# A change to a kernel

A Trainium2 kernel in raw Bass. Each change is traced through the code before it is run; then its result is given, and at the end why.

## The inputs

From the reference program:

~~~python
D_MODEL = 1024
BATCH = 1
SEQ = 256
DEPTH = 2
HEAD_DIM = 64
EPS = 1e-6
SWA_Q_HEADS = 8
SWA_KV_HEADS = 2
SWA_GROUP = SWA_Q_HEADS // SWA_KV_HEADS
WINDOW = 128
BLOCK = 128
SWA_WIDTH = SWA_Q_HEADS * HEAD_DIM
KV_WIDTH = SWA_KV_HEADS * HEAD_DIM
SSM_WIDTH = D_MODEL // 2
SSM_GROUP_CH = 16
SSM_GROUPS = SSM_WIDTH // SSM_GROUP_CH
SSM_STATE = 64
DT_MIN = 0.001
DT_MAX = 0.1
EVEN_IN = SWA_WIDTH + 2 * KV_WIDTH + SSM_WIDTH
EVEN_MIX = SWA_WIDTH + SSM_WIDTH
SB_HEADS = D_MODEL // HEAD_DIM
SB_WIDTH = SB_HEADS * HEAD_DIM
SB_BLOCK = 128
D_FF = -(-8 * D_MODEL // (3 * 256)) * 256
N_EVEN = (DEPTH + 1) // 2
N_ODD = DEPTH // 2
DEPTH_2 = 1
GLA_HEADS = 4
GLA_DK = 64
GLA_DV = 128
GLA_LOWRANK = 16
GLA_TAU = 16.0
GLA_CHUNK = 64
MOBA_HEADS = 8
MOBA_DH = 64
MOBA_BLOCK = 256
MOBA_TOPK = 3
MOBA_QCHUNK = 128
REL_BUCKETS = 32
REL_MAX_DIST = 128
MEM_LEN = 256
MEM_HEADS = 4
MEM_DH = 128
N_GROUPS = 4
EXPERTS_PER_GROUP = 8
N_EXPERTS = N_GROUPS * EXPERTS_PER_GROUP
def setup_inputs(seed=0):
    out = dict(first_inputs(seed))
    for name, value in second_inputs(seed + 1).items():
        if name != "x":
            out[name + "_2"] = value
    return out
def setup_inputs(seed=0):
    import zlib
    import numpy as np
    out = dict(_drawn_inputs(seed))
    spreads = {}
    factors = {'even_norm': 3.682,
     'q_norm': 5.761,
     'k_norm': 8.0,
     'sinks': 4.31,
     'ssm_a_re': 56.502,
     'ssm_c_im': 2.692,
     'ssm_b_glu': 8.0,
     'odd_norm': 2.729,
     'g_mem_2': 8.0,
     'g_mix_2': 3.109,
     'b_alpha_2': 3.601,
     'g_gla_head_2': 3.69,
     'g_cross_2': 8.0,
     'b_router_group_2': 28.896,
     'b_router_expert_2': 57.288,
     'g_final_2': 8.057,
     'g_moe_2': 8.0,
     'w_router_group_2': 2.77,
     'w_router_expert_2': 2.835}
    for name, (base, spread) in spreads.items():
        noise = np.random.default_rng([zlib.crc32(name.encode()), seed]).standard_normal(out[name].shape)
        drawn = base * np.exp(spread * noise) if base else spread * noise
        out[name] = __import__('jax').numpy.asarray(drawn.astype(out[name].dtype))
    for name, factor in factors.items():
        out[name] = (out[name] * factor).astype(out[name].dtype)
    return out
~~~

## The kernel

This version passes the check below. Parts that the changes do not touch are left out, as marked.

~~~python
from contextlib import ExitStack
import math
import numpy as np
import concourse.bass as bass
from concourse import mybir
F32 = mybir.dt.float32
F32R = mybir.dt.float32r
I32 = mybir.dt.int32
U32 = mybir.dt.uint32
ALU = mybir.AluOpType
ACT = mybir.ActivationFunctionType
AX = mybir.AxisListType
P = 128
T = 256
# ... lines 15 to 22 left out
CHUNKS = T // CHUNK
D_FF = 2816
REL_BUCKETS, REL_MAX_DIST = 32, 128
GLA_HEADS, GLA_CHUNK, GLA_TAU = 4, 64, 16.0
MOBA_HEADS = 8
MEM_HEADS = 4
N_GROUPS, PER_GROUP, N_EXPERTS, D_EXPERT = 4, 8, 32, 512
OFF_QG, OFF_KG, OFF_VG, OFF_RG, OFF_ALR = 0, 256, 512, 1024, 1536
OFF_QM, OFF_KM, OFF_VM, OFF_ZG, OFF_ZM = 1552, 2064, 2576, 3088, 4112
SLABS = 12
RING = 6
HI_SLABS = 4
PIECE = 2048
UNIT = 256
FFN_UNITS = D_FF // UNIT
LOOP_UNITS = 4
LOOP_PIECES = 3 * LOOP_UNITS
SLOTS = 32
TEAM = P // SLOTS
TEAMS = N_EXPERTS // TEAM
TEAM_PIECES = TEAM * 6
EXTRA = 10
EXPERT_SLAB = (7, 2, 3, 6, 4, 5, 10, 11, 8, 0, 9, 1)
STREAM = [("u", 2), ("kv", 1), ("q", 2), ("glu", 1), ("even_out_b", 2), ("even_out_a", 2), ("ffn0", 3 * FFN_UNITS),
          ("odd_q0", 2), ("odd_k0", 2), ("odd_v0", 2), ("odd_q1", 2), ("odd_k1", 2), ("odd_v1", 2),
          ("odd_out", 4), ("ffn1", 3 * FFN_UNITS),
          ("g_q", 1), ("g_k", 1), ("g_v", 2), ("g_r", 2), ("m_q", 2), ("m_k", 2), ("m_v", 2),
          ("z", 8), ("proj_g", 2), ("proj_m", 2), ("mix_out", 4),
          ("mem_k", 2), ("c_q", 2), ("mem_v", 2), ("c_out", 2), ("moe", TEAMS * TEAM_PIECES)]
FIRST_PIECE = {}
_n = 0
for _name, _count in STREAM:
    FIRST_PIECE[_name] = _n
    _n += _count
SPLIT_NAMES = (["ffn0"] + [f"odd_{c}{half}" for half in range(2) for c in "qkv"]
               + ["odd_out", "ffn1", "g_q", "g_k", "g_v", "g_r", "m_q", "m_k", "m_v", "z", "proj_g", "proj_m", "mix_out",
                  "mem_k", "c_q", "mem_v", "c_out"])
SPLIT_TILES = ["swa_o", "sb0_o", "sb1_o", "moba_o", "g_oT", "c_o"]
SPLIT_PIECES = [FIRST_PIECE[name] + i for name in SPLIT_NAMES for i in range(dict(STREAM)[name])]
SPLIT_NO = {k: h for h, k in enumerate(SPLIT_PIECES)}
SPLIT_NORMS = (1, 2, 3, 4, 5, 6)
PAIR_BANKS = {("odd_q0", 0): 6, ("odd_q0", 1): 7, ("g_q", 0): 6, ("g_k", 0): 7, ("mem_k", 1): 7, ("c_q", 0): 5, ("c_q", 1): 6, ("router", 0): 5, ("router", 1): 6}
OUT_HI_SLABS = {SLABS - HI_SLABS + SPLIT_NO[FIRST_PIECE["c_out"] + i] % HI_SLABS: i for i in range(2)}
EXPERT_FREE = [None if slab == 7 else FIRST_PIECE["c_q"] + 2 if slab == 6 else
               FIRST_PIECE["c_out"] + OUT_HI_SLABS[slab] + 1 if slab in OUT_HI_SLABS else
               FIRST_PIECE["mem_v"] + 2 if slab >= 8 else
               max(k for k in range(FIRST_PIECE["moe"]) if k % RING == slab) + 1 for slab in EXPERT_SLAB]
VA = ["v", "a"]
ATTENTION = [("_s", ["v"] * 8), ("_pt", VA * 4), ("_o", ["v", "a"])]
def attention_tiles(name):
    return [(name + part, who) for part, who in ATTENTION]
TILE_PLAN = ([("cols", ["v"]), ("norm0", VA * 2), ("u", ["a"] * 2), ("ssm_c", ["v"] * 2), ("kv", ["a"]),
              ("ssm_w", ["a"] * 8), ("q", ["a"]), ("ssm_k", ["a"]), ("q", ["a"]), ("swa_qT", ["a"] * 2), ("swa_kT", ["a"]),
              ("swa_s", ["v"] * 8)]
             + [("glu", ["a"] * 2), ("swa_pt", VA * 4), ("swa_o", ["v"] * 2), ("norm1", ["v"] * 4), ("norm2", ["v"] * 4), ("odd_q0", ["v"] * 2), ("odd_k0", ["v"] * 2), ("sb0_s", ["v"] * 8), ("odd_v0", VA),
                ("odd_q1", ["v"] * 2), ("odd_k1", ["v"] * 2), ("sb0_pt", VA * 4), ("sb0_o", ["v"] * 2), ("sb1_s", ["v"] * 8), ("odd_v1", VA),
# ... lines 79 to 87 stand in the diff
                ("router", ["v"] * 2), ("rank", ["v"])])
TILE_NO, TILE_NAME, TILE_WHO, TILE_COUNT = {}, [], [], {}
for _name, _who in TILE_PLAN:
    for _w in _who:
        _i = TILE_COUNT.get(_name, 0)
        TILE_NO[(_name, _i)] = len(TILE_WHO)
        TILE_COUNT[_name] = _i + 1
        TILE_NAME.append((_name, _i))
        TILE_WHO.append(_w)
ROW_NORM = {0: 0, 1: 8, 2: 16, 3: 24, 4: 32, 6: 40, 7: 48, 5: 56}
ROW_LOADS, MISC_LOADS = 18, 9
RESIDUAL_NO = {"even_out": 0, "ffn0": 1, "odd_out": 2, "ffn1": 3, "mix_out": 4, "c_out": 5, "moe": 6}
ROW_D, ROW_BGLU, ROW_BALPHA, ROW_QN, ROW_KN, ROW_ARE, ROW_AIM, ROW_FINAL, ROWS = 64, 68, 72, 74, 75, 76, 92, 108, 116
ROW_MOE, COLS = ROWS, ROWS + KT
ROUTE_FILLERS = 22, 6
GLU_FILLERS = 56
FILLERS = {}
RAW_NORMS = (1, 2, 3, 4)
RESIDUALS_BEFORE = {1: 1, 2: 2, 3: 3, 4: 4, 6: 5, 7: 6, 8: 7}
def bucket_ranges():
    n = np.arange(T)
    exact = REL_BUCKETS // 2
    nf = np.maximum(n, 1).astype(np.float32)
    large = exact + (np.log(nf / exact) / math.log(REL_MAX_DIST / exact) * (REL_BUCKETS - exact)).astype(np.int32)
    b = np.where(n < exact, n, np.minimum(large, REL_BUCKETS - 1))
    return [(int(k), int(n[b == k].min()), int(n[b == k].max())) for k in np.unique(b)]
class Order:
    def __init__(self, engine, sem):
        self.engine, self.sem, self.count = engine, sem, 0
    def mark(self, instruction):
        self.count += 1
        instruction.then_inc(self.sem, 1)
        return self.count
    def done(self, instruction):
        self.engine.wait_ge(self.sem, self.mark(instruction))
def build(nc, a, out):
    with ExitStack() as ctx:
        def sb(name, shape, dt=F32):
            return ctx.enter_context(nc.sbuf_tensor(name, shape, dt))
        def sb_over(name, shape, first, floats):
            return nc.alloc_sbuf_tensor_at(name, shape, F32R, offset=first + 4 * floats)
        def next_byte():
            return -(-nc.sbuf_base // 32) * 32
        def sem(name):
            return ctx.enter_context(nc.semaphore(name))
        ring_byte = next_byte()
        ring = sb("ring", [P, SLABS, PIECE])
        X = sb("X", [P, 2, D])
        XN = sb("XN", [P, 2, D])
        HT_byte = next_byte()
        HT = sb("HT", [P, KT, T])
        MT_byte = next_byte()
        MT = sb("MT", [P, KT, T])
        ident = sb("ident", [P, P])
        cols = sb("cols", [P, COLS])
        fixed = sb("fixed", [P, 2304])
# ... lines 144 to 207 left out
        m_q, m_k, m_v = at(3072, 4, T), at(4096, 4, T), at(5120, 2, 512)
        g_la, g_b, g_d1, g_d2 = at(6144, 2, T), at(6656, 2, T), at(7168, 2, T), at(7680, 2, T)
        g_x = [at(8192 + 512 * i, 2, T) for i in range(4)]
        g_kl, g_att, g_st, g_o = at(10240, 2, T), at(10752, 2, 4, P), at(11776, 2, 3, P), at(12544, 2, 4, P)
        g_gain = at(13568, 512)
        alrT = at(14080, T)
        S2, PT2 = at(6144, 8, 384), at(9216, 8, 384)
        g_osq = at(14336, 2, 4, P)
        sig = [at(c, 2, T) for c in (15360, 15872, 0, 512, 1024, 1536, 2048, 2560)]
# ... lines 217 to 238 left out
        earlier, ones, slot_no = at(4736, P), at(4864, P), at(4992, TEAM, SLOTS)
# ... lines 240 to 246 left out
        BT = XN[:, :, :].rearrange("p a (h k) -> p (a h) k", k=T)
        ps = ctx.enter_context(nc.psum_tensor("ps", [P, 8, 512], F32))
# ... lines 249 to 258 left out
        bias_stored, bias_loaded = sem("bias_stored"), sem("bias_loaded")
# ... lines 260 to 288 left out
        scored, expd, probs = sem("scores_ready"), sem("exp_ready"), sem("probs_ready")
        gla_y, gla_l, gla_d, gla_e, gla_in = (sem("gla_gate_arg"), sem("gla_log"), sem("gla_decay_args"),
# ... lines 291 to 335 left out
        def wait_all_emptied(eng, name):
            n = TILE_COUNT[name]
            for i in range(max(0, n - 2), n):
                wait_emptied(eng, name, i)
        def over_teams(eng, first, team, lower=None, peel=False):
# ... lines 341 to 359 left out
        ATT = {"moba": 0, "c": 1}
        block = ctx.enter_context(nc.Block())
        @block.sync
        def _(sp):
# ... lines 364 to 497 left out
            for name, off, n in (("g_q", OFF_QG, 1), ("g_k", OFF_KG, 1), ("g_v", OFF_VG, 2), ("g_r", OFF_RG, 2),
                                 ("m_q", OFF_QM, 2), ("m_k", OFF_KM, 2), ("m_v", OFF_VM, 2), ("z", OFF_ZG, 8)):
# ... lines 500 to 513 left out
        def _(pool):
# ... lines 515 to 576 left out
            pool.dma_start(BT, bass.AP(bias_dram.tensor, offset=P - 1, ap=[[383, P], [P * 384, 8], [1, T]]))\
                .then_inc(bias_loaded, 16)
# ... lines 579 to 590 left out
        def _(act):
# ... lines 592 to 624 left out
            def softmax_exp(name, S, heads, spans, scale=1.0):
                act.wait_ge(scored, ATT[name] + 1)
                for k, (c0, c1) in enumerate(spans):
                    for h in range(heads):
                        i = k * heads + h
                        ins = act.activation(S[:, h, c0:c1], S[:, h, c0:c1], ACT.Exp, bias=sm[:, 16 + i:17 + i],
                                             scale=scale, accum_out=sm[:, 32 + i:33 + i])
                return ins
# ... lines 633 to 825 left out
                    act.activation(four(S1, part), four(S1, part), ACT.Exp).then_inc(sb_expd, 1)
                if half == 0:
                    piece_hi_part("odd_v1", 1)
                pt_odd(name, A1, 384)
                for i in range(2):
                    out_hi_part(name + "_o", i, 4 * half + 2 * i)
                if half == 0:
                    for n in (0, 1):
                        piece_hi_part("odd_out", n)
            for n in range(3):
                piece_hi_part("ffn1", n)
            norm_columns_split(3)
            norm_sq(3, X)
            piece_hi_part("ffn1", 3)
            glu(1)
            piece_hi_part("g_q", 0)
            piece_hi_part("g_k", 0)
            piece_hi_part("g_v", 0)
            norm_columns_split(4)
            norm_sq(4, X)
            act.wait_ge(normed, 10)
            def empty_scaled(name, i, dst):
                b = full_tile(act, name, i)
                for tb in range(2):
                    ins = act.activation(dst[:, tb, 256 * i:256 * i + 256], b[:, tb * 256:tb * 256 + 256], ACT.Copy,
                                         scale=ms[:, 26 + tb:27 + tb])
                ins.then_inc(emptied["a"], 1)
            piece_hi_part("g_v", 1)
            piece_hi_part("g_r", 0)
            piece_hi_part("g_r", 1)
            for name, dst, later in (("g_v", g_v, "m_q"), ("g_r", g_r, "m_k")):
                for i in range(2):
                    empty_scaled(name, i, dst)
                    piece_hi_part(later, i)
            wait_emptied(act, "g_r", 1)
            act.activation(at(14336, 2, 512), g_r, ACT.Sigmoid).then_inc(r_sig, 1)
            for later in ("m_v", "z"):
                for i in range(2):
                    piece_hi_part(later, i)
            for i in range(2):
                empty_scaled("m_v", i, m_v)
                piece_hi_part("z", 2 + i)
            act.wait_ge(gla_y, 1)
            o.done(act.activation(g_d1, g_la, ACT.Abs))
            o.done(act.activation(g_d1, g_d1, ACT.Exp, scale=-1.0))
            act.activation(g_d2, g_d1, ACT.Ln, bias=one[:, 0:1]).then_inc(gla_l, 1)
            act.wait_ge(gla_d, 1)
            act.activation(g_x[0], g_d1, ACT.Exp, scale=1.0 / GLA_TAU)
            act.activation(g_x[1], g_d1, ACT.Exp, scale=-1.0 / GLA_TAU)
            act.activation(g_x[2], g_d2, ACT.Exp, scale=1.0 / GLA_TAU)
            act.activation(ssm[:, 21, 0:8], g_b.rearrange("p a (n c) -> p (a n) c", c=GLA_CHUNK)[:, :, GLA_CHUNK - 1],
                           ACT.Exp, scale=1.0 / GLA_TAU)
            act.activation(g_x[3], g_b, ACT.Exp, scale=1.0 / GLA_TAU).then_inc(gla_e, 1)
            def gates(tiles):
                for i in tiles:
                    wait_emptied(act, "z", i)
# ... lines 882 to 895 stand in the diff
                out_hi_part("moba_o", i, 4 + 2 * i)
# ... lines 897 to 903 stand in the diff
            norm_sq(5, mem_raw)
            def merged_hi(i):
                act.wait_ge(summed, i + 1)
                act.activation(HT_hi[:, 2 * i:2 * i + 2, :], HT[:, 2 * i:2 * i + 2, :], ACT.Copy).then_inc(summed_hi, 1)
            piece_hi_part("mix_out", 0)
            piece_hi_part("mix_out", 1)
            merged_hi(0)
            merged_hi(1)
            piece_hi_part("mix_out", 2)
            merged_hi(2)
            merged_hi(3)
            piece_hi_part("mix_out", 3)
            piece_hi_part("mem_k", 0)
            norm_columns_split(5, HTm_hi)
            piece_hi_part("mem_k", 1)
            piece_hi_part("c_q", 0)
            norm_sq(6, X)
            piece_hi_part("c_q", 1)
            empty("mem_k", 1, c_k[:, 2:4, :], 2)
            norm_columns_split(6)
            for i in range(2):
                piece_hi_part("mem_v", i)
            empty("c_q", 1, c_q[:, 2:4, :], 2)
            piece_hi_part("c_out", 0)
            softmax_exp("c", S3, 4, ((0, T), (T, 2 * T)), scale=float(P) ** -0.5).then_inc(expd, 1)
            empty("mem_v", 1, c_v[:, :, 256:512], 2)
            pt_odd("c", PT3, 512, 4)
            piece_hi_part("c_out", 1)
            for i in range(2):
                out_hi_part("c_o", i, 2 * i)
            norm_sq(7, X)
            norm_columns(7)
            act.wait_ge(rt_root, 1)
            for tb in range(2):
                act.activation(XN[:, tb, :].rearrange("p (k c) -> p c k", k=KT),
                               X[:, tb, :].rearrange("p (c k) -> p c k", k=KT), ACT.Copy,
                               scale=ms[:, 32 + tb:33 + tb]).then_inc(normed, 1)
            act.wait_ge(rt_arg, 1)
            for tb in range(2):
                q = rt[:, 128 * tb:128 * tb + 128]
                act.activation(q[:, 88:92], q[:, 32:36], ACT.Exp, bias=q[:, 93:94], accum_out=q[:, 92:93])
                act.activation(q[:, 94:95], q[:, 120:121], ACT.Exp).then_inc(rt_exp, 1)
            def gathered(g):
                act.wait_ge(m_gathered, g * 2 + 1)
                for kt in range(4):
                    act.activation(mGT[:, kt, :], ps[:, 0, kt * P:(kt + 1) * P], ACT.Copy,
                                   scale=moe_gain[:, kt:kt + 1]).then_inc(m_gt["a"], 1)
            def turned(g):
                act.wait_ge(m_turned, g + 1)
                act.activation(mSWT, ps[:, 6, 0:T], ACT.Copy).then_inc(m_swt, 1)
            def first(g):
                gathered(g)
                turned(g)
            def team(g, it, look):
                act.wait_ge(m_gate, g + 1)
                act.activation(mE, ps[:, 2, :], ACT.Sigmoid).then_inc(m_sig, 1)
# ... lines 960 to 979 left out
        def _(pe):
# ... lines 981 to 1143 left out
            def feature_major_split(name, count, hi=HT_hi, lo=HT_lo, first=0, after=None):
                for i in range(first, first + count):
                    wh, wl = split_piece(FIRST_PIECE[name] + i, KT)
                    b = open_tile(pe, name, i)
                    if (name, i) in PAIR_BANKS:
                        pe.wait_ge(residual, 4 * RESIDUALS_BEFORE[6])
                    for f in range(2):
                        for kt in range(KT):
                            if after and i == first and f == kt % 2 == 0:
                                wait_emptied(pe, after, kt // 2)
                            c = slice(f * P, (f + 1) * P)
                            ins = three_passes(b[:, f * T:(f + 1) * T], (wh[:, kt, c], wl[:, kt, c]),
                                               (hi[:, kt, :], lo[:, kt, :]), kt == 0, kt == KT - 1)
                            if i > first and f == kt == 0:
                                ins.then_inc(piece_used, 1)
                    ins.then_inc(bank_full, 1)
                pe.wait_ge(bank_full, full_count(name, first + count - 1))
                pe.nop().then_inc(piece_used, 1)
# ... lines 1162 to 1222 left out
            def scores(name, q, k, heads=range(8)):
                for h in heads:
                    b = open_tile(pe, name + "_s", h)
                    pe.matmul(b[:, 0:T], q(h)[:, P:T], k(h)[:, 0:T], start=True, stop=True)
                    pe.matmul(b[:, T:384], q(h)[:, 0:P], k(h)[:, 0:P], start=True, stop=True).then_inc(bank_full, 1)
# ... lines 1228 to 1319 left out
            scores("swa", lambda h: swa_qT[64 * (h % 2):64 * (h % 2) + 64, h // 2, :],
# ... lines 1321 to 1323 left out
            pe.wait_ge(s_yT, 2)
            feature_major("glu", 1, uT, 4)
            for half in range(2):
                turn_probs("swa", S0, (swa_probs, half + 1), range(4 * half, 4 * half + 4))
            pe.wait_ge(s_mixin, 1)
            output_part("even_out_b", (0,), 2, 2, 1)
            weighted_values("swa", PT0, lambda h, kb: qkv[:, kb, 640 + 64 * (h // 4):704 + 64 * (h // 4)])
            pe.wait_ge(s_mixin, 2)
            even_lo_of = lambda kt: even_lo[:, kt if kt < 4 else kt - 2, :]
            output_part_split("even_out_b", (1,), 3, 2, 1, MT_hi, even_lo_of)
            wait_all_emptied(pe, "swa_o")
            output_part_split("even_out_a", range(2), 0, 2, 1, MT_hi, even_lo_of)
            norm(1, wait=False, closes="even_out")
            glu(0)
            norm(2, wait=False, closes="ffn0")
            feature_major_pair(2, (("odd_q0", 0), ("odd_q0", 1)))
            spread_roots(2)
            feature_major_split("odd_k0", 2)
            for half in range(2):
                name = f"sb{half}"
                wait_all_emptied(pe, f"odd_q{half}")
                wait_all_emptied(pe, f"odd_k{half}")
                scores(name, lambda h: oq[64 * (h % 2):64 * (h % 2) + 64, 4 * half + h // 2, :],
                       lambda h: ok[64 * (h % 2):64 * (h % 2) + 64, 4 * half + h // 2, :])
                token_major_split(f"odd_v{half}", 2)
                if half == 0:
                    feature_major_split("odd_q1", 2)
                    feature_major_split("odd_k1", 2)
                else:
                    output_part_split("odd_out", range(2), 0, 0, 3, MT_hi, odd_lo_of)
                for part in range(2):
                    turn_probs(name, S1, (sb_expd, 2 * half + part + 1), range(4 * part, 4 * part + 4))
                wait_all_emptied(pe, f"odd_v{half}")
                weighted_values(name, A1, lambda h, kb: ov[:, kb, 512 * half + 64 * h:512 * half + 64 * h + 64])
                if half == 0:
                    wait_all_emptied(pe, name + "_o")
            output_part_split("odd_out", range(2, 4), 2, 0, 3, MT_hi, odd_lo_of, tiles="sb1_o")
            norm(3, wait=False, closes="odd_out")
            glu(1)
            norm(4, wait=False, closes="ffn1")
            feature_major_pair(4, (("g_q", 0), ("g_k", 0)))
            spread_roots(4)
            token_major_split("g_v", 2)
            token_major_split("g_r", 2)
            b = open_tile(pe, "g_alr", 0)
            for part in (HT_hi, HT_lo):
                for kt in range(KT):
                    ins = pe.matmul(b[0:16, 0:T], alr_w[:, kt, :], part[:, kt, :].bitcast(F32),
                                    start=(part is HT_hi and kt == 0), stop=(part is HT_lo and kt == KT - 1))
            ins.then_inc(bank_full, 1)
            wait_emptied(pe, "g_alr", 0)
            b = open_tile(pe, "g_a", 0)
            for hp in range(2):
                ins = pe.matmul(b[:, hp * T:(hp + 1) * T], alpha_w[:, hp * P:(hp + 1) * P], alrT[0:16, :],
                                start=True, stop=True)
            ins.then_inc(bank_full, 1)
# ... lines 1380 to 1386 stand in the diff
                for hp in range(2):
                    ins = pe.transpose(b[:, tb * T + hp * P:tb * T + (hp + 1) * P], g_x[2][:, hp, tb * P:(tb + 1) * P],
                                       ident[:, :])
            ins.then_inc(bank_full, 1)
            for odd in range(2):
                b = open_tile(pe, "g_att", odd)
                r = slice(64 * odd, 64 * odd + 64)
                for tb in range(2):
                    for hp in range(2):
                        c = (2 * tb + hp) * P
                        ins = pe.matmul(b[:, c:c + P], g_x[1][r, hp, tb * P:(tb + 1) * P],
                                        g_x[0][r, hp, tb * P:(tb + 1) * P], start=True, stop=True)
                ins.then_inc(bank_full, 1)
            wait_emptied(pe, "g_kT", 0)
            for t, chunks in enumerate(((0, 2), (1,))):
                b = open_tile(pe, "g_kv", t)
                c0 = GLA_CHUNK * t
                for hp, n in ((hp, n) for hp in range(2) for n in chunks):
                    col = hp * 256 + (n // 2) * P
                    for hh in range(2):
                        h = 2 * hp + hh
                        ins = pe.matmul(b[64 * hh:64 * hh + 64, col:col + P],
                                        g_kl[c0:c0 + 64, n // 2, 64 * h:64 * h + 64],
# ... lines 1410 to 1415 stand in the diff
                b = open_tile(pe, "g_o", odd)
                for tb, hp in ((tb, hp) for tb in range(2) for hp in range(2)):
                    h, hh, c = 2 * hp + odd, 64 * odd, (2 * tb + hp) * P
                    pe.matmul(b[:, c:c + P], g_att[:, tb, h, :], g_v[:, tb, h * P:(h + 1) * P],
                              start=True, stop=False, skip_group_check=True)
                    for e in range(2):
                        n = 2 * tb + e
                        if n:
                            ins = pe.matmul(b[64 * e:64 * e + 64, c:c + P],
                                            g_x[3][hh:hh + 64, hp, 64 * n:64 * n + 64],
# ... lines 1426 to 1434 stand in the diff
            for i in range(2):
                b = open_tile(pe, "g_oT", i)
                for hh in range(2):
                    for tb in range(2):
                        ins = pe.transpose(b[:, hh * T + tb * P:hh * T + (tb + 1) * P], g_o[:, tb, 2 * i + hh, :],
                                           ident[:, :])
                ins.then_inc(bank_full, 1)
            feature_major_split("z", 2, first=6)
            wait_all_emptied(pe, "g_oT")
            projection_split("proj_g", MT_hi[:, 0:4, :], mixer_lo[:, 0:4, :])
            wait_all_emptied(pe, "moba_o")
            projection_split("proj_m", MT_hi[:, 4:8, :], mixer_lo[:, 4:8, :])
            output_part_split("mix_out", range(3), 0, 0, 3, HT_hi, lambda kt: HT_lo[:, kt, :], merged)
            norm(5, wait=False)
            output_part_split("mix_out", range(3, 4), 3, 0, 3, HT_hi, lambda kt: HT_lo[:, kt, :], merged)
            output_done("mix_out")
            feature_major_split("mem_k", 2, HTm_hi, HTm_lo, after="norm5")
            norm(6, wait=False)
            feature_major_pair(6, (("c_q", 0), ("c_q", 1)))
            wait_all_emptied(pe, "mem_k")
            for h in range(MEM_HEADS):
                wait_emptied(pe, "c_q", h // 2)
                b = open_tile(pe, "c_s", h)
                for tb in range(2):
                    ins = pe.matmul(b[:, tb * T:(tb + 1) * T], c_q[:, h, tb * P:(tb + 1) * P], c_k[:, h, :],
                                    start=True, stop=True)
                ins.then_inc(bank_full, 1)
            token_major_split("mem_v", 2, HTm_hi, HTm_lo)
            pe.wait_ge(probs, 2)
            for h in range(MEM_HEADS):
                b = open_tile(pe, "c_pt", h)
                for kb in range(2):
                    for tb in range(2):
                        ins = pe.transpose(b[:, kb * T + tb * P:kb * T + (tb + 1) * P],
                                           S3[:, h, tb * T + kb * P:tb * T + (kb + 1) * P], ident[:, :])
                ins.then_inc(bank_full, 1)
            wait_all_emptied(pe, "mem_v")
            for t in range(2):
                b = open_tile(pe, "c_o", t)
                for hh in range(2):
                    h = 2 * t + hh
                    wait_emptied(pe, "c_pt", h)
                    for kb in range(2):
                        ins = pe.matmul(b[:, hh * T:(hh + 1) * T], c_v[:, kb, h * P:(h + 1) * P],
                                        PT3[:, h, kb * T:(kb + 1) * T], start=(kb == 0), stop=(kb == 1))
                ins.then_inc(bank_full, 1)
            output_part_split("c_out", range(2), 0, 0, 1, MT_hi, lambda kt: c_lo[:, kt, :], tiles="c_o")
            norm(7, wait=False, closes="c_out")
            logits = [bank("router", tb)[:, 0:36] for tb in range(2)]
            for kt in range(KT):
                if kt % 2 == 0:
                    wait_emptied(pe, "norm7", kt // 2)
                for tb in range(2):
                    ins = pe.matmul(logits[tb], HT[:, kt, tb * P:(tb + 1) * P], router_w[:, kt, :],
                                    start=(kt == 0), stop=(kt == KT - 1))
                    if kt == KT - 1:
# ... lines 1491 to 1618 left out
        def _(ve):
# ... lines 1620 to 1676 left out
            def masked_scores(name, S, mask, heads=range(8)):
                for h in heads:
                    b = full_tile(ve, name + "_s", h)
                    parts = mask(h)
                    for c0, c1, m in parts:
                        ins = ve.tensor_tensor(S[:, h, c0:c1], b[:, c0:c1], m, ALU.add)
                    ins.then_inc(emptied["v"], 1)
                ve.wait_ge(emptied["v"], emptied_count(name + "_s", heads[-1])[1])
            def maxima(S, heads, spans, scale=1.0, sink=None):
                n = heads * len(spans)
                for k, (c0, c1) in enumerate(spans):
                    c = o.mark(ve.tensor_reduce(sm[:, k * heads:(k + 1) * heads], S[:, :, c0:c1], AX.X, ALU.max))
                ve.wait_ge(v_order, c)
                if sink is not None:
                    o.done(ve.tensor_tensor(sm[:, 0:n], sm[:, 0:n], sink, ALU.max))
                c = o.mark(ve.tensor_scalar(sm[:, 16:16 + n], sm[:, 0:n], -scale, None, ALU.mult))
                if sink is not None:
                    c = o.mark(ve.tensor_tensor(sm[:, 64:64 + n], sink, sm[:, 0:n], ALU.subtract))
                ve.wait_ge(v_order, c)
                ve.nop().then_inc(scored, 1)
            def normalise(S, heads, spans, count, sink=False):
                ve.wait_ge(expd, count)
                n = heads * len(spans)
                if sink:
                    o.done(ve.tensor_tensor(sm[:, 32:32 + n], sm[:, 32:32 + n], sm[:, 48:48 + n], ALU.add))
                o.done(ve.reciprocal(sm[:, 80:80 + n], sm[:, 32:32 + n]))
                for k, (c0, c1) in enumerate(spans):
                    r = sm[:, 80 + k * heads:80 + (k + 1) * heads].unsqueeze(2).to_broadcast([P, heads, c1 - c0])
                    ins = ve.tensor_tensor(S[:, :, c0:c1], S[:, :, c0:c1], r, ALU.mult)
                ins.then_inc(probs, 1)
# ... lines 1707 to 1719 left out
            def piece_lo_part(name, n, it=None):
                k = FIRST_PIECE[name] + n
                h = SPLIT_NO[k]
                ve.wait_ge(hi_made, h + 1 if it is None else it * LOOP_PIECES + (h + 1))
                ve.tensor_tensor(piece_lo[k % RING][:, :], ring[:, k % RING, :],
                                 piece_hi[:, h % HI_SLABS, :].bitcast(F32), ALU.subtract).then_inc(split, 1)
# ... lines 1726 to 1935 left out
            spans = ((0, T), (T, 384))
            by_half = lambda v, half: v.rearrange("p (k h) -> p k h", k=2)[:, :, 4 * half:4 * half + 4]
            def local_maxima(half):
                m, neg, gap, sink = (by_half(v, half) for v in (sm[:, 0:16], sm[:, 16:32], sm[:, 64:80], sinks[:, :]))
                for k, (c0, c1) in enumerate(spans):
# ... lines 1941 to 1947 left out
            def local_normalise(half):
# ... lines 1949 to 1952 left out
                for k, (c0, c1) in enumerate(spans):
                    S = S0[:, 4 * half:4 * half + 4, c0:c1]
# ... lines 1955 to 1960 left out
            masked_scores("swa", S0, local, range(4))
# ... lines 1962 to 1965 left out
            masked_scores("swa", S0, local, range(4, 8))
# ... lines 1967 to 2017 left out
            for half in range(2):
                name = f"sb{half}"
                for part in range(2):
                    masked_scores(name, S1, lambda h: [(0, 384, mask_sb[:, :])], range(4 * part, 4 * part + 4))
# ... lines 2022 to 2031 left out
                for part in range(2):
                    S, A, R = (flat(v[:, 4 * part:4 * part + 4, :]) for v in (S1, A1, R1))
# ... lines 2034 to 2060 left out
            piece_lo_part("g_q", 0)
            piece_lo_part("g_k", 0)
            add_residual(3)
            norm_columns_split(4)
            norm(4, X)
            def by_root(name, i, dst, scale=1.0):
                b = full_tile(ve, name, i).rearrange("p (a t) -> p a t", a=2)
                ve.scalar_tensor_tensor(dst, b, scale, roots[4][1].unsqueeze(1).to_broadcast([P, 2, T]), ALU.mult, ALU.mult)\
                    .then_inc(emptied["v"], 1)
            piece_lo_part("g_v", 0)
            keep_roots(4)
            by_root("g_q", 0, g_q, 0.125)
            piece_lo_part("g_v", 1)
            by_root("g_k", 0, g_k)
            o.mark(ve.memset(g_att, 0.0))
            for name in ("g_r", "m_q"):
                for i in range(2):
                    piece_lo_part(name, i)
            b = full_tile(ve, "g_alr", 0)
            ve.tensor_tensor(alrT[0:16, :], b[0:16, 0:T], roots[4][1][0:16, :], ALU.mult).then_inc(emptied["v"], 1)
            b = full_tile(ve, "g_a", 0)
            for hp in range(2):
                ins = ve.tensor_scalar(g_la[:, hp, :], b[:, hp * T:(hp + 1) * T],
                                       cols[:, ROW_BALPHA + hp:ROW_BALPHA + hp + 1], None, ALU.add)
            ins.then_inc(emptied["v"], 1)
            wait_emptied(ve, "g_a", 0)
            ve.nop().then_inc(gla_y, 1)
            for i in range(2):
                piece_lo_part("m_k", i)
            ve.wait_ge(r_sig, 1)
            re = at(14336, 2, 512)
            c = o.mark(ve.tensor_tensor(re, re, g_r, ALU.mult))
            for i in range(2):
                by_root("m_q", i, m_q[:, 2 * i:2 * i + 2, :], 0.125)
            for i in range(2):
                piece_lo_part("m_v", i)
            for i in range(2):
                by_root("m_k", i, m_k[:, 2 * i:2 * i + 2, :])
            for i in range(4):
                piece_lo_part("z", i)
            ve.wait_ge(gla_l, 1)
            fl = lambda v: v.rearrange("p a b -> p (a b)")
            o.done(ve.scalar_tensor_tensor(fl(g_la), fl(g_la), 0.0, fl(g_d2), ALU.min, ALU.subtract))
            for hp in range(2):
                c = o.mark(ve.tensor_tensor_scan(g_b[:, hp, :], scan_chunks[:, :], g_la[:, hp, :], 0.0,
                                                 ALU.mult, ALU.add))
            ve.wait_ge(v_order, c)
            ch = lambda v: v.rearrange("p a (n c) -> p (a n) c", c=GLA_CHUNK)
            mid = ch(g_b)[:, :, GLA_CHUNK // 2 - 1:GLA_CHUNK // 2].to_broadcast([P, 8, GLA_CHUNK])
            end = ch(g_b)[:, :, GLA_CHUNK - 1:GLA_CHUNK].to_broadcast([P, 8, GLA_CHUNK])
            ve.tensor_tensor(ch(g_d1), ch(g_b), mid, ALU.subtract)
            ve.tensor_tensor(ch(g_d2), end, ch(g_b), ALU.subtract).then_inc(gla_d, 1)
            for i in range(2):
                by_root("z", i, sig[i])
            ve.wait_ge(gla_e, 1)
            wait_emptied(ve, "g_k", 0)
# ... lines 2117 to 2122 stand in the diff
                b = full_tile(ve, "g_att", odd)
                for tb, hp in ((tb, hp) for tb in range(2) for hp in range(2)):
                    c = (2 * tb + hp) * P
                    ins = ve.copy_predicated(g_att[:, tb, 2 * hp + odd, :], causal[:, :], b[:, c:c + P])
                ins.then_inc(emptied["v"], 1)
            b1 = full_tile(ve, "g_kv", 1)
            b02 = bank("g_kv", 0)
            for hp in range(2):
                o.done(ve.tensor_copy(g_st[:, hp, 0, :], b02[:, hp * 256:hp * 256 + P]))
                ins = ve.scalar_tensor_tensor(g_st[:, hp, 1, :], g_st[:, hp, 0, :],
                                              ssm[:, 21, 4 * hp + 1:4 * hp + 2], b1[:, hp * 256:hp * 256 + P],
                                              ALU.mult, ALU.add)
                o.done(ins)
            for hp in range(2):
                ve.scalar_tensor_tensor(g_st[:, hp, 2, :], g_st[:, hp, 1, :], ssm[:, 21, 4 * hp + 2:4 * hp + 3],
                                        b02[:, hp * 256 + P:hp * 256 + 2 * P], ALU.mult, ALU.add)\
# ... lines 2139 to 2144 stand in the diff
            for tb in range(2):
                o.mark(ve.tensor_tensor(gsq[:, tb], g_o[:, tb], g_o[:, tb], ALU.mult))
            ve.wait_ge(v_order, o.count)
            for tb in range(2):
# ... lines 2149 to 2164 stand in the diff
            ve.wait_ge(v_order, o.count)
            ve.wait_ge(gain_loaded, 16)
            for tb in range(2):
                o.mark(ve.tensor_tensor(g_o[:, tb], g_o[:, tb], gg, ALU.mult))
# ... lines 2169 to 2177 stand in the diff
                out_lo_part("moba_o", i, 4 + 2 * i, mixer_lo[:, 4 + 2 * i:6 + 2 * i, :])
            for i in range(2):
                out_lo_part("g_oT", i, 2 * i, mixer_lo[:, 2 * i:2 * i + 2, :])
            piece_lo_part("proj_g", 0)
            piece_lo_part("proj_g", 1)
            by_root("z", 6, sig[6])
            piece_lo_part("proj_m", 0)
            by_root("z", 7, sig[7])
            piece_lo_part("proj_m", 1)
            for i in range(4):
                b = full_tile(ve, "proj_g", i).rearrange("p (a b) -> p a b", a=2)
                ve.wait_ge(z_sig, i + 1)
                ve.tensor_tensor(HT[:, 2 * i:2 * i + 2, :], b, sig[i], ALU.mult).then_inc(emptied["v"], 1)
                if i == 2:
                    piece_lo_part("mix_out", 0)
            wait_emptied(ve, "proj_g", 3)
            piece_lo_part("mix_out", 1)
            for i in range(4):
                b = full_tile(ve, "proj_m", i).rearrange("p (a b) -> p a b", a=2)
                t = ptmp[:, i % 2, :].rearrange("p (a b) -> p a b", a=2)
                ve.wait_ge(z_sig, i + 5)
                ve.tensor_tensor(t, b, sig[4 + i], ALU.mult).then_inc(emptied["v"], 1)
                wait_emptied(ve, "proj_m", i)
                h = HT[:, 2 * i:2 * i + 2, :]
                ve.tensor_tensor(h, h, t, ALU.add).then_inc(summed, 1)
                ve.wait_ge(summed_hi, i + 1)
                ve.tensor_tensor(HT_lo[:, 2 * i:2 * i + 2, :], h, HT_hi[:, 2 * i:2 * i + 2, :].bitcast(F32), ALU.subtract)\
                    .then_inc(merged, 1)
                if i == 2:
                    piece_lo_part("mix_out", 2)
            norm(5, mem_raw)
            piece_lo_part("mix_out", 3)
            piece_lo_part("mem_k", 0)
            norm_columns_split(5, HTm_hi, HTm_lo)
            piece_lo_part("mem_k", 1)
            add_residual(4)
            piece_lo_part("c_q", 0)
            norm(6, X)
            piece_lo_part("c_q", 1)
            empty("mem_k", 0, c_k[:, 0:2, :], 2)
            norm_columns_split(6)
            for i in range(2):
                piece_lo_part("mem_v", i)
            empty("c_q", 0, c_q[:, 0:2, :], 2)
            for h in range(MEM_HEADS):
                empty("c_s", h, S3[:, h, :])
            wait_emptied(ve, "c_s", 3)
            spans = ((0, T), (T, 2 * T))
            maxima(S3, 4, spans, scale=float(P) ** -0.5)
            empty("mem_v", 0, c_v[:, :, 0:256], 2)
            piece_lo_part("c_out", 0)
            normalise(S3, 4, spans, 2)
            pt_even("c", PT3, 512, 4)
            for i in range(2):
                out_lo_part("c_o", i, 2 * i, c_lo[:, 2 * i:2 * i + 2, :])
            piece_lo_part("c_out", 1)
# ... lines 2234 to 2379 left out
~~~

## The check

Each version is built for the chip and then run in the instruction-level simulator with its race detector on. The run must end, and the outputs must be finite and agree with the reference within bounds. A version can fail by a data race, a semaphore race, a deadlock, NaN or inf, wrong values, a read of memory that it has not written, or a refusal by the build. The simulator fills memory that was never written with NaN and refuses most reads of bytes that still belong to an earlier tile.

## Change 1, to the kernel above

~~~diff
--- before.py
+++ after.py
@@ -79,9 +79,9 @@
                 ("sb1_pt", VA * 4), ("sb1_o", ["v"] * 2)]
              + [("norm3", ["v"] * 4), ("norm4", ["v"] * 4),
                 ("g_q", ["v"]), ("g_k", ["v"]), ("g_v", ["a"] * 2), ("g_r", ["a"] * 2), ("g_alr", ["v"]),
-                ("g_a", ["v"]), ("m_q", ["v"] * 2), ("m_k", ["v"] * 2), ("m_v", ["a"] * 2), ("z", ["v"] * 2),
-                ("g_kT", ["v"]), ("g_att", ["v"] * 2), ("g_kv", ["v"] * 2), ("g_o", ["a"] * 2)]
-             + [("moba_s", ["v"] * 8), ("z", ["v"] * 4), ("moba_pt", VA * 4), ("moba_o", ["v"] * 2),
+                ("g_a", ["v"]), ("m_q", ["v"] * 2), ("m_k", ["v"] * 2), ("m_v", ["a"] * 2), ("z", ["v"] * 3),
+                ("g_kT", ["v"]), ("g_att", ["v"] * 2), ("g_kv", ["v"] * 2), ("z", ["v"])]
+             + [("moba_s", ["v"] * 8), ("g_o", ["a"] * 2), ("z", ["v"] * 2), ("moba_pt", VA * 4), ("moba_o", ["v"] * 2),
                 ("g_oT", ["v"] * 2), ("z", ["v"] * 2), ("proj_g", ["v"] * 4), ("proj_m", ["v"] * 4),
                 ("norm5", ["v"] * 4), ("mem_k", VA), ("norm6", ["v"] * 4), ("c_q", VA),
                 ("c_s", ["v"] * 4), ("mem_v", VA), ("c_pt", VA * 2), ("c_o", ["v"] * 2), ("norm7", VA * 2),
@@ -882,14 +882,14 @@
                     act.activation(sig[i], sig[i], ACT.Sigmoid).then_inc(z_sig, 1)
                     if i < 4:
                         piece_hi_part("z", 4 + i)
-            gates((0, 1))
+            gates((0, 1, 2, 3))
+            softmax_exp("moba", S2, 8, ((0, T), (T, 384))).then_inc(expd, 1)
             for odd in range(2):
                 b = full_tile(act, "g_o", odd).rearrange("p (b h v) -> p b h v", b=2, h=2)
                 for tb in range(2):
                     ins = act.activation(g_o[:, tb, odd::2, :], b[:, tb], ACT.Copy)
                 ins.then_inc(emptied["a"], 1)
-            softmax_exp("moba", S2, 8, ((0, T), (T, 384))).then_inc(expd, 1)
-            gates((2, 3, 4, 5))
+            gates((4,))
             pt_odd("moba", PT2, 384)
             piece_hi_part("proj_g", 0)
             for i in range(2):
@@ -897,7 +897,7 @@
             for i in range(2):
                 out_hi_part("g_oT", i, 2 * i)
             piece_hi_part("proj_g", 1)
-            gates((6,))
+            gates((5, 6))
             piece_hi_part("proj_m", 0)
             gates((7,))
             piece_hi_part("proj_m", 1)
@@ -1380,7 +1380,7 @@
             feature_major_split("m_q", 2)
             feature_major_split("m_k", 2)
             token_major_split("m_v", 2)
-            feature_major_split("z", 2)
+            feature_major_split("z", 3)
             pe.wait_ge(gla_in, 1)
             b = open_tile(pe, "g_kT", 0)
             for tb in range(2):
@@ -1410,6 +1410,9 @@
                                         g_v[c0:c0 + 64, n // 2, h * P:(h + 1) * P], start=True, stop=True,
                                         skip_group_check=True)
                 ins.then_inc(bank_full, 1)
+            feature_major_split("z", 1, first=3)
+            scores("moba", lambda h: m_q[64 * (h % 2):64 * (h % 2) + 64, h // 2, :],
+                   lambda h: m_k[64 * (h % 2):64 * (h % 2) + 64, h // 2, :])
             pe.wait_ge(gla_st, 1)
             wait_all_emptied(pe, "g_att")
             for odd in range(2):
@@ -1426,9 +1429,7 @@
                                             g_st[hh:hh + 64, hp, n - 1, :], start=False, stop=True,
                                             skip_group_check=True)
                 ins.then_inc(bank_full, 1)
-            scores("moba", lambda h: m_q[64 * (h % 2):64 * (h % 2) + 64, h // 2, :],
-                   lambda h: m_k[64 * (h % 2):64 * (h % 2) + 64, h // 2, :])
-            feature_major_split("z", 4, first=2)
+            feature_major_split("z", 2, first=4)
             turn_probs("moba", S2, (probs, 1))
             weighted_values("moba", PT2, lambda h, kb: m_v[:, kb, 64 * h:64 * h + 64])
             pe.wait_ge(gla_out, 1)
@@ -2117,6 +2118,8 @@
             for x, s in zip(g_x, (g_q, g_k, g_k, g_q)):
                 ins = ve.tensor_tensor(x, x, s, ALU.mult)
             ins.then_inc(gla_in, 1)
+            ve.wait_ge(gla_in, 1)
+            by_root("z", 2, sig[2])
             empty("g_kT", 0, g_kl, 2)
             ve.wait_ge(v_order, o.count)
             for odd in range(2):
@@ -2139,6 +2142,13 @@
                     .then_inc(emptied["v"], 1)
             wait_emptied(ve, "g_kv", 1)
             ve.nop().then_inc(gla_st, 1)
+            by_root("z", 3, sig[3])
+            ve.wait_ge(bias_loaded, 16)
+            masked_scores("moba", S2, lambda h: [(0, T, BT[:, h, :]), (T, 384, BT[:, h, P:T])])
+            maxima(S2, 8, spans)
+            for i in range(4, 6):
+                piece_lo_part("z", i)
+            normalise(S2, 8, spans, 1)
             wait_emptied(ve, "g_o", 1)
             gg = g_gain.rearrange("p (h v) -> p h v", h=4)
             gsq = arena[:, 9216:10240].rearrange("p (b h v) -> p b h v", b=2, h=4)
@@ -2149,16 +2159,8 @@
                 o.mark(ve.tensor_reduce(sm[:, 100 + 4 * tb:104 + 4 * tb], gsq[:, tb], AX.X, ALU.add))
             ve.wait_ge(v_order, o.count)
             ve.tensor_scalar(sm[:, 100:108], sm[:, 100:108], 1.0 / P, None, ALU.mult).then_inc(head_sq, 1)
-            ve.wait_ge(bias_loaded, 16)
-            masked_scores("moba", S2, lambda h: [(0, T, BT[:, h, :]), (T, 384, BT[:, h, P:T])])
-            maxima(S2, 8, spans)
-            for i in range(4, 6):
-                piece_lo_part("z", i)
             ve.wait_ge(head_sq, 1)
             rsqrt(sm[:, 100:108], sm[:, 140:148])
-            for i in (2, 3):
-                by_root("z", i, sig[i])
-            normalise(S2, 8, spans, 1)
             for tb in range(2):
                 r = sm[:, 140 + 4 * tb:144 + 4 * tb].unsqueeze(2).to_broadcast([P, 4, P])
                 o.mark(ve.tensor_tensor(g_o[:, tb], g_o[:, tb], r, ALU.mult))
@@ -2169,9 +2171,9 @@
             ve.wait_ge(v_order, o.count)
             ve.tensor_tensor(g_o.rearrange("p b h v -> p b (h v)"), g_o.rearrange("p b h v -> p b (h v)"), re,
                              ALU.mult).then_inc(gla_out, 1)
-            for i in range(4, 6):
-                by_root("z", i, sig[i])
+            by_root("z", 4, sig[4])
             piece_lo_part("z", 6)
+            by_root("z", 5, sig[5])
             pt_even("moba", PT2, 384)
             piece_lo_part("z", 7)
             for i in range(2):
~~~

### Trace

1. The hunks, in order.
- TILE_PLAN: the order becomes z0-2, g_kT, g_att, g_kv, z3, moba_s (8), g_o (2), z4-5, moba_pt. The z count is 3+1+2+2 = 8, as before.
- ScalarE: `gates((0, 1, 2, 3))`, then `softmax_exp("moba")`, then the g_o copies, then `gates((4,))`; `gates((5, 6))` later. Touches sig[0..6], S2, g_o, `scored`, `expd`, `z_sig`.
- TensorE: first z batch grows to 3 tiles.
- TensorE: z3 and `scores("moba")` move in front of `pe.wait_ge(gla_st, 1)` and the g_o matmuls.
- TensorE: the later z batch becomes tiles 4 and 5.
- VectorE: `ve.wait_ge(gla_in, 1)` and `by_root("z", 2, sig[2])` are added.
- VectorE: `by_root("z", 3)`, `masked_scores("moba", S2)`, `maxima`, `piece_lo_part("z", 4..5)`, `normalise` move to just after `gla_st`.
- VectorE: the same lines leave their old place.
- VectorE: `by_root("z", 5)` moves after `piece_lo_part("z", 6)`.

2. Arena ranges in floats, from the `at` lines. `S2 = at(6144, 8, 384)` covers 6144 to 9216, head h at 6144+384h. Under it lie g_la 6144, g_b 6656, g_d1 7168, g_d2 7680, g_x[0] 8192, g_x[1] 8704 to 9216. `PT2 = at(9216, 8, 384)` covers 9216 to 12288, over g_x[2] 9216, g_x[3] 9728, g_kl 10240, g_att 10752, and g_st from 11776. `gsq = arena[:, 9216:10240]` lies over PT2 heads 0, 1 (to 9984) and part of head 2. g_o is 12544 to 13568. sig[2] is at 0, sig[3] at 512.

3. Does the earlier write of S2 destroy data that the g_o matmuls still need? Those read g_att, g_v, `g_x[3]` and g_st, none inside 6144 to 9216. g_x[0] and g_x[1] are read by the g_att matmuls, and VectorE passed `full_tile(ve, "g_att", odd)` for both tiles before `masked_scores`. ScalarE's reads of g_d1, g_d2, g_b end at `then_inc(gla_e, 1)`, met by `ve.wait_ge(gla_e, 1)`. S2 is free at its new place.

4. Do sig[2] and sig[3] overwrite g_q or g_k too early? The definitions of g_q and g_k are left out. Their printed readers are the four products ending in `ins.then_inc(gla_in, 1)`, and the added `ve.wait_ge(gla_in, 1)` stands between those and both writes. g_v, also defined in left-out lines, is read after this point, but sig[2] and sig[3] occupy only the first 1024 floats; no printed line places it there.

5. Deadlock over weight pieces? TensorE's z2 needs its hi and lo parts: `piece_hi_part("z", 2 + i)` precedes the GLA activations and `for i in range(4): piece_lo_part("z", i)` precedes `gla_in`. So z0-3 are fed. `piece_lo_part("z", 4)` and `piece_lo_part("z", 5)` need hi z4 and z5, made in gates 0 and 1. Gates 2 and 3 call `piece_hi_part("z", 6)` and 7 before the softmax; with RING = 6 and HI_SLABS = 4 these depend on z0-z3 being used, which TensorE does before `scores("moba")` with no wait on `expd`. The body of `piece_hi_part` is left out. No printed cycle.

6. Tile order per engine against the plan. TensorE opens z0-2, g_kT, g_att, g_kv, z3, moba_s, g_o, z4-5, moba_pt. VectorE empties z2, g_kT, g_att, g_kv, z3, moba_s0-7, z4, z5, even moba_pt; ScalarE empties g_o0, g_o1, odd moba_pt. All three follow the plan. `z_sig` still rises in order 0 to 7, `probs` reaches 1 at the moba `normalise`, `scored` reaches 1 at its `maxima`.

7. What orders `pt_odd("moba", PT2, 384)` on ScalarE against gsq on VectorE? gsq is written by `ve.tensor_tensor(gsq[:, tb], g_o, g_o, mult)` and read by `ve.tensor_reduce(sm[:, 100 + 4 * tb:...], gsq[:, tb])`. In the passing version both came before `normalise(S2, 8, spans, 1)`, so the chain was gsq, `probs` = 1, `turn_probs("moba", S2, (probs, 1))`, `bank_full`, ScalarE's write of PT2 head 1. After the change `normalise` raises `probs` first, and gsq follows after `wait_emptied(ve, "g_o", 1)`. That chain no longer covers gsq.

8. Is there a second chain? ScalarE runs `gates((4,))` before `pt_odd`, and a gate begins with `wait_emptied(act, "z", i)`. Tile z4 is emptied by `by_root("z", 4, sig[4])`, which stands after the gsq product, the reduce, several `ve.wait_ge(v_order, o.count)` lines that cover the marked gsq instructions, and the `gla_out` instruction. So ScalarE's first PT2 write follows the last gsq read. This wait closes the suspicion of step 7. `pt_even` on VectorE comes later still, behind the same `v_order` waits.

9. PT2 also covers g_x[3], g_att and g_st, read by the g_o matmuls. VectorE passes `wait_emptied(ve, "g_o", 1)` before gsq and before `pt_even`; ScalarE passes `full_tile(act, "g_o", odd)` for both tiles before `pt_odd`. The gsq write over g_x[2] and g_x[3] sits behind the same wait. Ordered.

10. A cycle from delaying z4 and z5? TensorE fills z4, z5, then moba_pt tiles, each `open_tile` waiting on an earlier tile of its bank; the bank rule is left out. z4 and z5 are emptied with no wait on moba_pt in front: `piece_lo_part("z", 6)` needs hi z6, made in gate 2. `pt_odd` needs no z5 gate. `gla_out` needs g_o copies, which follow the softmax, which needs only `scored`. VectorE's `normalise` waits `expd`, which needs gates 2 and 3 (z2, z3 emptied earlier) and `scored`. With eight moba_s tiles before g_o, VectorE empties them without needing g_o. `b02 = bank("g_kv", 0)` is released by the per-hp increments, unchanged, and z3 follows it in the plan. No wait is left unmet.

11. Columns of `sm`: maxima 0-32, sums 32-48, reciprocals 80-96, head sums 100-108, roots 140-148. They are disjoint; the scratch of `rsqrt` is left out. Gate 5's in-place sigmoid of sig[5] now follows the `out_hi_part` calls, and its reader waits `z_sig >= i + 5` with i = 1, that is 6, the sixth increment. Gate 6 needs z6, which TensorE fills after g_oT, with lo z6 and hi z6 already made. BT is read after `ve.wait_ge(bias_loaded, 16)`, moved with it.

12. Weighing. No printed line shows a fault. The riskiest new access is ScalarE's write of PT2 head 1 over gsq, which lost its order through `probs`; it should be closed by `wait_emptied(act, "z", 4)` in `gates((4,))`, met only by `by_root("z", 4, sig[4])` after the gsq reads. The next is sig[2] over the start of the arena, behind `ve.wait_ge(gla_in, 1)`. Residual risk lies in the left-out piece and bank helpers. The version is expected to pass.

Verdict before the run: it passes the check (chance of passing: 69 in 100).

### Result

The version failed with a data race.

~~~text
PsumBankConflict: PSUM bank conflict (core 0): PE WRITE(ps) and the earlier DVE READ(ps) both use PSUM bank 0, partitions 0-31, and nothing orders them: the earlier instruction is DVE instruction #625 and engine PE is only synchronized with DVE instructions through #624.
Prior Instruction I-9948 : DVE TensorScalarPtr out=[dt.float32@arena_set+12416:[[17424, 128], [1, 128]]] in=[dt.float32@arena_set+12288:[[17424, 128], [1, 128]], dt.float32@ssm_set+342:[[384, 128], [1, 1]], dt.float32@ps_set+384:[[4096, 128], [1, 128]]] op0=AluOpType.mult reverse0=False op1=AluOpType.add reverse1=False apply_transpose=False is_tensor_scalar_addr=False is_scalar_tensor_tensor=True is_tensor_tensor_scan=False negate_second_output=False  update:S[vector_emptied]++1
Current Instruction I-6625 :  PE Matmult wait:S[vector_emptied]>=88 out=[dt.float32@ps_set:[[4096, 128], [1, 256]]] in=[dt.float32@arena_set+1119232:[[17424, 64], [1, 256]], dt.float32@arena_set+1118336:[[17424, 64], [1, 128]]] start_tensor_calc=True stop_tensor_calc=True tile_size=(64, 128) tile_position=(64, 0) 
~~~

## Trying a fix

The message pairs a PE matmul, waiting for `vector_emptied` >= 88, with DVE instruction #625, which reads PSUM bank 0 at column 384. The matmul's operands, on partitions 64 up at arena columns 4096 and 3200, are `m_k` and `m_q` of head 1: tile `moba_s` 1. The read is the hp = 1 pass over `b02`, tile `g_kv` 0. Both hp passes read `b02`, yet the hp = 0 pass already raises the first of two counts, which stands for `g_kv` 0. Formerly `pe.wait_ge(gla_st, 1)` covered both passes before later tiles; the change moved `scores("moba", ...)` above it. Likely `open_tile` waits for that first count alone. The repair must make TensorE wait for `g_kv` 1's count before the scores; this keeps the early order, and no other printed release precedes its tile's last read.

~~~diff
--- before.py
+++ after.py
@@ -1412,4 +1412,5 @@
                 ins.then_inc(bank_full, 1)
             feature_major_split("z", 1, first=3)
+            wait_emptied(pe, "g_kv", 1)
             scores("moba", lambda h: m_q[64 * (h % 2):64 * (h % 2) + 64, h // 2, :],
                    lambda h: m_k[64 * (h % 2):64 * (h % 2) + 64, h // 2, :])
~~~

The count of `g_kv` 1 is raised by the hp = 1 instruction, the read named in the message, so every moba score follows both reads of `b02`. VectorE reaches that instruction without needing z3 or the scores, so the wait adds no printed cycle. z3 is opened before it and likely takes a bank of `g_att`. The remaining risk is a second fault in left-out piece, ring or `rsqrt` code that the first race hid. Chance of passing: 85 in 100.

The patched version passed the check.

The run confirms that the added wait orders both passes of the releasing loop, and with them every read of `b02`, before the matmul; the patched version was not run on a chip. The patch cures the fault. It gives up the overlap of the scores with the hp = 1 pass, and it also holds `moba_s` 0, which the message does not name. "The repair must" is too strong: VectorE could instead raise both counts after its second pass. What `open_tile` waits for and z3's bank were guesses at left-out lines. For `moba_s` 1 the message supports the first guess: its wait for 88 reaches only #624, one instruction short of the hp = 1 pass.

## Why change 1 failed

The rule that decides is in the Trainium skill, PSUM — Partial Sum Buffer: two engines on one bank and quadrant at once collide even on disjoint columns, with an error status and mostly wrong reads. Before the change the scores stood behind `gla_st`, raised after `wait_emptied(ve, "g_kv", 1)`. On a chip the fault would show whenever the two accesses overlap in time (inferred, not run).

The trace in hindsight. Step 10 went wrong: "`b02 = bank("g_kv", 0)` is released by the per-hp increments, unchanged, and z3 follows it in the plan." It closed on "unchanged" and did not ask whether the increment counted for g_kv 0 sits on the last read of that tile.

Step 1 recorded that the scores move in front of `pe.wait_ge(gla_st, 1)`, but step 3 examined only the SBUF range of S2, and no step asked which PSUM banks that wait guarded. The bank rule is left out, yet the eleven tiles g_kv 0, g_kv 1, z3 and moba_s 0 to 7 outnumber the eight banks. Some bank therefore had to be reused ahead of the `gla_st` wait, and the bank of g_kv 0 had to be suspected. The reuse of that bank named in the message came with moba_s 1, not with z3.

The gsq and PT2 suspicion of steps 7 and 8 was closed correctly on the printed lines, and the patched version keeps that order. Step 12 was wrong to call ScalarE's write of PT2 head 1 the riskiest new access and to find no fault in the printed lines: the riskiest was TensorE's early write to a bank that VectorE was still reading, and the loop over `b02` with its two increments was printed.

To carry over. When matmuls that open new PSUM tiles are moved ahead of a wait, check each recently filled bank: the increment that the release count refers to must not come before the last read of that bank has finished, unless another wait still orders that read before the new matmul. Being the right one by number is not enough.
